# A change to a kernel

A Trainium2 kernel in raw Bass. Each change is traced through the code before it is run; then its result is given, and at the end why.

## The inputs

From the reference program:

~~~python
D_MODEL = 1024
BATCH = 1
SEQ = 256
DEPTH = 2
EPS = 1e-6
ATT_HEAD_DIM = 64
ATT_WIDTH = D_MODEL // 2
ATT_HEADS = ATT_WIDTH // ATT_HEAD_DIM
Q_BLOCK = 128
POOL_WIDTH = D_MODEL // 4
POOL_WINDOWS = (2, 4, 8, 16)
POOL_GROUPS = len(POOL_WINDOWS)
POOL_GROUP_DIM = POOL_WIDTH // POOL_GROUPS
SSM_WIDTH = D_MODEL - ATT_WIDTH - POOL_WIDTH
SSM_GROUP_CH = 16
SSM_GROUPS = SSM_WIDTH // SSM_GROUP_CH
SSM_STATE = 64
IN_COLS = 3 * ATT_WIDTH + ATT_HEADS + POOL_WIDTH + SSM_WIDTH
IN_SPLITS = (ATT_WIDTH, 2 * ATT_WIDTH, 3 * ATT_WIDTH, 3 * ATT_WIDTH + ATT_HEADS,
             3 * ATT_WIDTH + ATT_HEADS + POOL_WIDTH)
PEER_HEADS = 8
PEER_KEYS = 128
PEER_EXPERTS = PEER_KEYS * PEER_KEYS
PEER_QDIM = 256
PEER_HALF = PEER_QDIM // 2
PEER_TOPK = 16
PEER_CHUNK = 128
kernel_name = 'hybrid_fox_pool_s5_peer'
_drawn_inputs = setup_inputs
def setup_inputs(seed: int = 0) -> dict:
    key = jax.random.key(seed)
    ks = jax.random.split(key, 26)
    L, D = DEPTH, D_MODEL
    f32 = jnp.float32
    def nrm(k, shape, scale):
        return jax.random.normal(k, shape, f32) * scale
    def gain(k, shape):
        return 1.0 + 0.05 * jax.random.normal(k, shape, f32)
    n_idx = jnp.arange(SSM_STATE, dtype=f32)
    return {
        'x': nrm(ks[0], (BATCH, SEQ, D), 1.0),
        'norm1_g': gain(ks[1], (L, D)),
        'w_in': nrm(ks[2], (L, D, IN_COLS), D ** -0.5),
        'f_bias': jax.random.uniform(ks[3], (L, ATT_HEADS), f32, 1.0, 5.0),
        'q_gain': gain(ks[4], (L, ATT_HEAD_DIM)),
        'k_gain': gain(ks[5], (L, ATT_HEAD_DIM)),
        'pool_w': nrm(ks[6], (L, POOL_GROUPS, POOL_GROUP_DIM, POOL_GROUP_DIM), POOL_GROUP_DIM ** -0.5),
        'pool_scale': gain(ks[7], (L, POOL_WIDTH)),
        'ssm_a_re': -0.5 + 0.01 * jax.random.normal(ks[8], (L, SSM_GROUPS, SSM_STATE), f32),
        'ssm_a_im': math.pi * n_idx + 0.01 * jax.random.normal(ks[9], (L, SSM_GROUPS, SSM_STATE), f32),
        'ssm_log_dt': jax.random.uniform(ks[10], (L, SSM_GROUPS), f32, math.log(1e-3), math.log(1e-1)),
        'ssm_b_re': nrm(ks[11], (L, SSM_GROUPS, SSM_STATE, SSM_GROUP_CH), (2 * SSM_GROUP_CH) ** -0.5),
        'ssm_b_im': nrm(ks[12], (L, SSM_GROUPS, SSM_STATE, SSM_GROUP_CH), (2 * SSM_GROUP_CH) ** -0.5),
        'ssm_c_re': nrm(ks[13], (L, SSM_GROUPS, SSM_GROUP_CH, SSM_STATE), 0.5),
        'ssm_c_im': nrm(ks[14], (L, SSM_GROUPS, SSM_GROUP_CH, SSM_STATE), 0.5),
        'ssm_d': gain(ks[15], (L, SSM_WIDTH)),
        'glu_w': nrm(ks[16], (L, SSM_WIDTH, SSM_WIDTH), SSM_WIDTH ** -0.5),
        'glu_b': nrm(ks[17], (L, SSM_WIDTH), 0.01),
        'out_norm_g': gain(ks[18], (L, D)),
        'w_out': nrm(ks[19], (L, D, D), D ** -0.5),
        'norm2_g': gain(ks[20], (L, D)),
        'peer_wq': nrm(ks[21], (L, D, PEER_HEADS * PEER_QDIM), D ** -0.5),
        'peer_keys': nrm(ks[22], (L, PEER_HEADS, 2, PEER_KEYS, PEER_HALF), PEER_HALF ** -0.5),
        'peer_u': nrm(ks[23], (L, PEER_EXPERTS, D), D ** -0.5),
        'peer_v': nrm(ks[24], (L, PEER_EXPERTS, D), PEER_HEADS ** -0.5),
    }
def setup_inputs(seed=0):
    import zlib
    import numpy as np
    out = dict(_drawn_inputs(seed))
    spreads = {}
    factors = {'ssm_a_re': 6.416, 'glu_b': 5.617}
    for name, (base, spread) in spreads.items():
        noise = np.random.default_rng([zlib.crc32(name.encode()), seed]).standard_normal(out[name].shape)
        drawn = base * np.exp(spread * noise) if base else spread * noise
        out[name] = __import__('jax').numpy.asarray(drawn.astype(out[name].dtype))
    for name, factor in factors.items():
        out[name] = (out[name] * factor).astype(out[name].dtype)
    return out
~~~

## The kernel

This version passes the check below. Parts that the changes do not touch are left out, as marked.

~~~python
from contextlib import ExitStack
import numpy as np
import concourse.bass as bass
from concourse import mybir
F32 = mybir.dt.float32
U32 = mybir.dt.uint32
ALU = mybir.AluOpType
ACT = mybir.ActivationFunctionType
AX = mybir.AxisListType
P = 128
D = 1024
KD = D // P
SEQ = 256
TILES = SEQ // P
# ... lines 15 to 17 left out
HEADS, DH = 8, 64
PAIRS = HEADS // 2
WINDOWS = (2, 4, 8, 16)
GROUPS, STATE, GCH = 16, 64, 16
SB = GROUPS * STATE // P
BCH = 2 * GCH
PH, KEYS, TOPK = 8, 128, 16
EXPERTS = KEYS * KEYS
PICKS = PH * TOPK
# ... lines 27 to 44 left out
for _name, _w in (("g1", 8), ("qg", 1), ("kg", 1), ("pscale", 2), ("dskip", 2), ("glub", 2), ("og", 8),
                  ("fbias", 1), ("wf", KD * HEADS), ("gluw", 512), ("poolw", 256), ("cre", SB * BCH),
                  ("cim", SB * BCH), ("g2", D)):
# ... lines 48 to 52 left out
for _name, _w in (("are", SB), ("aim", SB), ("ldt", SB), ("bre", SB * BCH), ("bim", SB * BCH)):
    TAB[_name] = (_at, _at + _w)
    _at += _w
TAB_W = _at
# ... lines 57 to 74 stand in the diff
ROUTES = tuple((f"route{h}",) for h in range(1, PH))
def script():
    order = [("mix", s, 0) if type(s) is str else ("mix",) + s for s in MIX0]
    for n in range(STEPS):
        if n == 0:
            rows = [(0, r) for r in ROUTES] + [(1, r) for r in MIX1]
        else:
            rows = [(n + 1, r) for r in MIX + ROUTES] if n + 1 < STEPS else []
# ... lines 83 to 124 left out
def trunk(nc, x, consts, small, tabs, weights, experts, out):
    ctx = ExitStack()
    with ctx:
        def sb(name, shape, dt=F32):
            return ctx.enter_context(nc.sbuf_tensor(name, shape, dt))
        def sem(name):
            return ctx.enter_context(nc.semaphore(name))
# ... lines 132 to 134 left out
        ring = sb("ring", [P, 2, CHUNK_W])
        slot = sb("slot", [P, SLOTS, 2 * D])
        xs = sb("xs", [P, TILES, D])
        h2 = sb("h2", [P, 2, D])
        hT = sb("hT", [P, KD, P])
        W = [sb(f"work{i}", [P, D]) for i in range(4)]
        rot = sb("rot", [P, 2, SB, P])
        carry = sb("carry", [P, 2, SB])
        base = sb("base", [P, 24, SB])
        bT = sb("bT", [P, 2, 2, P])
        ncim = sb("ncim", [P, SB * BCH])
        ogq = sb("ogq", [P, 2])
        hglub = sb("hglub", [P, 2])
# ... lines 148 to 154 stand in the diff
        V = sb("V", [P, TILES, HEADS * DH])
        cT = sb("cT", [P, SEQ])
        def fg_(n):
            where = slot[0:HEADS, 0, :] if n == 1 else W[2][0:HEADS, :]
            return where[:, 0:5 * P].rearrange("p (a b) -> p a b", a=5)
        def qk_(n):
            return (slot[:, 1, 0:D], slot[:, 1, D:2 * D]) if n == 1 else (W[1][:, :], W[0][:, :])
        def turning(n):
            return ring[:, 1, 0:D] if n == 0 else W[2][:, :]
        def u_at(n):
            return PB[:, 3, 0:256] if n == 1 else PX[:, 0, 0:256]
        def p_at(n):
# ... lines 167 to 176 stand in the diff
        rB = sb("rB", [P, 3, P])
        st = sb("st", [P, 8])
        ssqk = sb("ssqk", [P, 3, 16])
        qTs = W[2][:, 0:512].rearrange("p (a b) -> p a b", a=2)
        sc = W[2][:, 512:1024].rearrange("p (a b) -> p a b", a=2)
        cand = W[3][:, 0:768].rearrange("p (a b) -> p a b", a=3)
        sc2 = W[3][:, 768:1024]
# ... lines 184 to 192 left out
        gate = sb("gate", [P, 2, PICKS])
# ... lines 194 to 196 left out
        PX = ctx.enter_context(nc.psum_tensor("PX", [P, 2, 512], F32))
        PB = ctx.enter_context(nc.psum_tensor("PB", [P, 4, 512], F32))
# ... lines 199 to 210 left out
        S = {name: sem(name) for name in names}
# ... lines 212 to 216 left out
        def s_(name, rows=P):
            a, b = SMALL[name]
            return sml[0:rows, a:b]
        def t_(name):
# ... lines 221 to 227 stand in the diff
                if kind == "open":
                    opened(a, b)
                elif kind == "close":
                    closed(a, b)
                elif a in pieces:
                    pieces[a](b)
                elif a.rstrip("0123456789") in pieces:
                    pieces[a.rstrip("0123456789")](b, int(a.lstrip("abcdefghijklmnopqrstuvwxyz")))
        def rotate(tt, lag, link, scratch, sizes):
            for m in sizes:
                if m == 1:
                    lag(tt(rot[:, 0, :, 0], base[:, 9, :], ones[:, 0:SB], ALU.add))
                    link(tt(rot[:, 1, :, 0], base[:, 11, :], ones[:, 0:SB], ALU.mult))
                er = rot[:, 0, :, m - 1:m].to_broadcast([P, SB, m])
                ei = rot[:, 1, :, m - 1:m].to_broadcast([P, SB, m])
                lo = [rot[:, r, :, 0:m] for r in range(2)]
                hi = [rot[:, r, :, m:2 * m] for r in range(2)]
                t = [scratch[:, i * 512:i * 512 + SB * m].rearrange("p (a b) -> p a b", a=SB) for i in range(2)]
                lag(tt(t[0], lo[1], ei, ALU.mult))
                lag(tt(t[1], lo[1], er, ALU.mult))
                lag(tt(hi[0], lo[0], er, ALU.mult))
                lag(tt(hi[1], lo[0], ei, ALU.mult))
                lag(tt(hi[0], hi[0], t[0], ALU.subtract))
                link(tt(hi[1], hi[1], t[1], ALU.add))
        block = ctx.enter_context(nc.Block())
        @block.sync
        def _(sp):
            sp.dma_start(cst[:, :], consts).then_inc(S["cst_in"], 16)
            sp.dma_start(xs[:, 0, :], x[0]).then_inc(S["x_in0"], 16)
            sp.dma_start(tabp[:, :], tabs[0]).then_inc(S["tab_in"], 16)
            sp.dma_start(sml[:, :], small[0]).then_inc(S["small_in0"], 16)
            for i in range(CH_ROUTE):
                sp.dma_start(slot[:, i, :], weights[0, i, :, 0:KD * 256]).then_inc(chunk_in[i], 16)
                if i == 1:
                    sp.dma_start(xs[:, 1, :], x[1]).then_inc(S["x_in1"], 16)
            for c, (n, i) in enumerate(RING):
                if n == 1 and RING[c - 1][0] == 0:
                    sp.wait_ge(S["rot_ready"], 1)
                    sp.wait_ge(S["bT_ready"], 1)
                    sp.dma_start(tabp[:, :], tabs[1]).then_inc(S["tab_in"], 16)
                if n == 2 and RING[c - 1][0] == 1:
# ... lines 269 to 275 stand in the diff
                sp.dma_start(ring[:, c % 2, 0:w], weights[n // TILES, i, :, 0:w]).then_inc(S[f"ring_in{c % 2}"], 16)
            for n in range(2, STEPS):
                for half in range(2):
                    cols = slice(half * 512, half * 512 + 512)
                    sp.wait_ge(S["drained"], 2 * n + half + 1)
                    sp.dma_start(out[n - 2, :, cols], xs[:, n % 2, cols]).then_inc(S["out_written"], 16)
            sp.wait_ge(S["out_written"], 64)
        @block.gpsimd
        def _(pool):
# ... lines 285 to 289 left out
            def lag(ins):
# ... lines 291 to 323 left out
            R, Pr, Pi = b(8), b(9), b(11)
            def exp_start(l):
                pool.wait_ge(S["tab_in"], 16 * (l + 1))
                if l:
                    pool.wait_ge(S["states_ready"], TILES)
# ... lines 329 to 355 left out
            def coefficients(l):
                pool.tensor_copy(b(10), b(8)).then_inc(S["doubled"], 1)
# ... lines 358 to 360 left out
                link(tt(b(13), b(13), Pi, ALU.add))
                link(tt(b(12), b(12), Pr, ALU.add))
# ... lines 363 to 366 left out
                link(tt(b(16), b(16), b(17), ALU.add))
# ... lines 368 to 370 left out
                link(tt(b(17), b(18), b(23), ALU.mult))
                link(pool.tensor_scalar(b(20), R, 1.0, None, ALU.add))
# ... lines 373 to 380 stand in the diff
                q = [b_bar_(l)[:, i * 256:i * 256 + 256] for i in range(4)]
                link(tt(v4(q[0]), v4(t_("bre")), cre, ALU.mult))
# ... lines 383 to 386 left out
                tt(q[2], q[2], q[3], ALU.add).then_inc(S["bbar_ready"], 1)
            def tab(n, part):
                l = n // TILES
                if part == 0:
                    exp_start(l)
                elif part == 1:
# ... lines 393 to 399 left out
                elif part in (5, 6, 7):
                    if l:
                        rotate(tt, lag, link, W[1], ((1, 2, 4, 8, 16), (32,), (64,))[part - 5])
                    if part == 7 and l:
                        pool.tensor_copy(base[:, 21, :], Pr).then_inc(S["rot_ready"], 1)
            run(dict(tab=tab), gather, lambda n, quad: None)
        @block.scalar
        def _(act):
# ... lines 408 to 413 left out
            def told(ins, name):
                counts[name] = counts.get(name, 0) + 1
                ins.then_inc(S[name], 1)
                act.wait_ge(S[name], counts[name])
            act.wait_ge(S["cst_in"], 16)
            def rms(n, ready, count, col, sumsq, done):
# ... lines 420 to 422 left out
                told(act.activation(st[:, col + 1:col + 2], st[:, col:col + 1], ACT.Sqrt,
                               bias=eps), done)
            def normA(n):
                if n == TILES:
                    act.wait_ge(S["rot_ready"], 2)
                if n < TILES:
# ... lines 429 to 431 left out
            def dt(n):
                l = n // TILES
                act.wait_ge(S["tab_in"], 16 * (l + 1))
# ... lines 435 to 459 stand in the diff
                act.wait_ge(S["chunk_used"], uses(n, CH_K + 1))
                if n >= 2:
                    act.wait_ge(S["y_psum"], n + 1)
                b = qk_banks(n)[0]
                told(act.activation(qk_(n)[0], PB[:, b:b + 2, :].rearrange("p a b -> p (a b)"), ACT.Square,
# ... lines 465 to 480 stand in the diff
                    if h >= 0:
                        evict(n, h)
                for h in (2 * i, 2 * i + 1):
                    if h < HEADS:
                        H = HEADS * n + h
                        act.wait_ge(S["nmax_ready"], H + 1)
                        if H >= 2:
                            act.wait_ge(S["probT_psum"], H - 1)
                        told(act.activation(prob[:, h % 2, 0:w], PX[:, h % 2, 0:w], ACT.Exp,
                                            bias=att_s[:, 0, h:h + 1], accum_out=att_s[:, 1, h:h + 1]), "exp_ready")
            def pool_(n):
                act.wait_ge(S["pool_psum"], n + 1)
                told(act.copy(h2[:, n % 2, 512:768], PB[:, 3, 0:256]), "pool_ready")
            def sq(n):
                act.wait_ge(S["attT_ready"], n + 1)
                link(act.activation(W[1][:, 0:512], h2[:, n % 2, 0:512], ACT.Square, scale=(HEADS * DH) ** -0.5))
                act.wait_ge(S["mixT_ready"], n + 1)
                link(act.activation(W[1][:, 512:768], h2[:, n % 2, 768:1024], ACT.Square, scale=1 / 16))
                act.wait_ge(S["s_ready"], n + 1)
                told(act.activation(W[1][:, 768:1024], sT[:, :, :].rearrange("p a b -> p (a b)"), ACT.Square,
                               scale=1 / 64), "sq_ready")
            def merge(n):
                act.wait_ge(S["norm_psum"], n + 1)
                told(act.activation(rB[:, :, :].rearrange("p a b -> p (a b)"), PB[:, 0, 0:3 * P], ACT.Sqrt,
                               bias=eps), "norm_rms")
            def x1_(n):
                rms(n, "x1_ready", n + 1, 2, "sumsq_x1", "rms_x1")
            def h2T(n):
# ... lines 509 to 512 left out
            def rp(n, h=0):
                R = PH * n + h
                act.wait_ge(S["qT_psum"], R + 1)
                if R >= 2:
                    act.wait_ge(S["chunk_used"], uses((R - 2) // PH, CH_ROUTE + (R - 2) % PH))
                told(act.copy(qTs[:, h % 2, :], PB[:, 2 + h % 2, 0:256]), "qTs_ready")
            def route(n, h):
                R = PH * n + h
                act.wait_ge(S["chunk_used"], uses(n, CH_ROUTE + h))
                if R >= 2:
                    act.wait_ge(S["routed"], R - 1)
# ... lines 524 to 526 left out
                act.wait_ge(S["top_ready"], R + 1)
                told(act.activation(bs[:, 1, :], bs[:, 0, :], ACT.Exp, bias=rs[:, 0:1],
                               accum_out=rs[:, 1:2]), "gexp_ready")
            def weigh(n, quad):
                G = QUADS * n + quad
                act.wait_ge(S["arg_ready"], G + 1)
                act.activation(ge[:, 4, G % 2, :], ge[:, 2, G % 2, :], ACT.Tanh,
                               scale=GELU_S).then_inc(S["tanh_ready"], 1)
                act.wait_ge(S["w_ready"], G + 1)
                for i in range(GRP - ((n, quad) in BY_VECTOR)):
                    d = by_tensor(GRP * G + i)
                    if d >= DIAGS:
# ... lines 539 to 545 stand in the diff
            chain = [0]
            def link(ins):
                chain[0] += 1
# ... lines 549 to 551 left out
            def told(ins, name):
                counts[name] = counts.get(name, 0) + 1
                ins.then_inc(S[name], 1)
                dve.wait_ge(S[name], counts[name])
            def tt(o, a, b, op):
                return dve.tensor_tensor(o, a, b, op)
            def lag(ins):
# ... lines 559 to 562 left out
            def inverse(n):
                dve.wait_ge(S["tab_in"], 16 * (n // TILES + 1))
                lag(tt(base[:, 22, :], t_("are"), t_("are"), ALU.mult))
# ... lines 566 to 575 stand in the diff
                if n == TILES:
                    dve.wait_ge(S["bT_psum"], 2)
                dve.wait_ge(S["rms_x"], n + 1)
                link(dve.reciprocal(st[:, 4:5], st[:, 1:2]))
                told(dve.tensor_scalar(W[0][:, :], xs[:, n % 2, :], st[:, 4:5], None, ALU.mult), "xn_ready")
            def normT(n):
                if n % TILES == 0:
                    dve.wait_ge(S[f"small_in{n // TILES}"], 16)
                for half in range(2):
                    dve.wait_ge(S["xT_psum"], 2 * n + half + 1)
# ... lines 586 to 604 stand in the diff
                link(dve.scalar_tensor_tensor(fg[:, 4, :], fg[:, 0, :], 0.0, fg[:, 3, :], ALU.min, ALU.subtract))
                told(dve.tensor_tensor_scan(cT[0:HEADS, t * P:t * P + P], ones[0:HEADS, :], fg[:, 4, :],
                                            cT[0:HEADS, P - 1:P] if t else 0.0, ALU.mult, ALU.add), "c_ready")
            w3 = [w[:, :].rearrange("p (a b) -> p a b", a=SB) for w in W]
            cos_, sin_ = rot[:, 0, :, :], rot[:, 1, :, :]
            def bu(n):
                dve.wait_ge(S["rot_ready"], n // TILES + 1)
                dve.wait_ge(S["bu_psum"], n + 1)
                drive = PB[:, :, :].rearrange("p j (f r t) -> p r (j f) t", f=2, r=2)
# ... lines 614 to 618 left out
            def scan(n):
# ... lines 620 to 622 left out
                for r in range(2):
                    for b in range(SB):
                        part = W[r][:, b * P:b * P + P]
                        ins = dve.tensor_tensor_scan(part, base[:, 20, b:b + 1].to_broadcast([P, P]), part,
                                                     carry[:, r, b:b + 1] if n % TILES else 0.0, ALU.mult, ALU.add)
                link(ins)
            def back(n):
# ... lines 630 to 633 left out
            def back_im(n):
                link(tt(w3[1], w3[1], cos_, ALU.mult))
                link(tt(w3[0], w3[0], sin_, ALU.mult))
                link(tt(w3[1], w3[1], w3[0], ALU.add))
                link(dve.tensor_copy(carry[:, 0, :], w3[3][:, :, P - 1]))
# ... lines 639 to 656 stand in the diff
            def qkn(n):
                b = qk_banks(n)[0]
                dve.wait_ge(S["qksq_ready"], n + 1)
                told(dve.tensor_reduce(ssqk[:, 0, :], qk_(n)[0].rearrange("p (a b) -> p a b", a=16), AX.X,
                                  ALU.add), "qkss_ready")
                dve.wait_ge(S["qkrms_ready"], n + 1)
                link(dve.reciprocal(ssqk[:, 2, :], ssqk[:, 1, :]))
                told(tt(qk_(n)[1].rearrange("p (a b) -> p a b", a=16),
                   PB[:, b:b + 2, :].rearrange("p c (a b) -> p (c a) b", a=8),
                   ssqk[:, 2, :].unsqueeze(2).to_broadcast([P, 16, DH]), ALU.mult), "qkn_ready")
            def qkT(n):
                t = n % TILES
                dve.wait_ge(S["qkT_psum"], n + 1)
                qp, kp = (b.rearrange("p (a b) -> p a b", a=PAIRS) for b in qk_banks(n)[1:])
                for o in range(2):
                    r = slice(64 * o, 64 * o + 64)
                    link(dve.tensor_scalar(qTz[r, t, :, o, :], qp[r], s_("qg")[r], DH ** -0.5, ALU.mult, ALU.mult))
                told(dve.tensor_scalar(kT[:, :, t * P:t * P + P], kp, s_("kg"), None, ALU.mult), "qkT_ready")
            def norm_prob(n, h):
                w = P * (n % 2 + 1)
                dve.wait_ge(S["exp_ready"], HEADS * n + h + 1)
# ... lines 678 to 695 stand in the diff
                    ins = dve.tensor_scalar(h2[:, n % 2, 768 + pr * P:768 + pr * P + P],
                                            PB[:, 3, 256 + pr * P:256 + pr * P + P],
                                            s_("pscale")[:, pr:pr + 1], None, ALU.mult)
                told(ins, "mixT_ready")
            def merge(n):
                dve.wait_ge(S["norm_rms"], n + 1)
                link(dve.reciprocal(rB[:, :, :], rB[:, :, :]))
                for k in range(KD):
                    src, g, sec = ((h2[:, n % 2, k * P:k * P + P], s_("og")[:, k:k + 1], 0) if k < 4 else
                                   (h2[:, n % 2, 768 + (k - 4) * P:768 + (k - 3) * P], s_("og")[:, k:k + 1], 1) if k < 6
                                   else (sT[:, k - 6, :], ogq[:, k - 6:k - 5], 2))
                    ins = dve.scalar_tensor_tensor(W[0][:, k * P:k * P + P], src, g, rB[:, sec, :], ALU.mult, ALU.mult)
                told(ins, "merged_ready")
            def x1_(n):
                dve.wait_ge(S["chunk_used"], uses(n, CH_OUT + 3))
                x1 = xs[:, n % 2, :]
# ... lines 712 to 734 left out
            def route(n, h):
                l = n // TILES
                R = PH * n + h
                dve.wait_ge(S["sc_ready"], R + 1)
# ... lines 739 to 760 left out
                dve.wait_ge(S["gexp_ready"], R + 1)
# ... lines 762 to 764 left out
            def drain(n):
# ... lines 766 to 768 left out
                for half in range(2):
                    x_half = xs[:, n % 2, half * 512:half * 512 + 512]
                    told(tt(x_half, x_half, acc[:, half, :], ALU.add), "drained")
            def ge_(i, G):
                return ge[:, i, G % 2, :]
            def dots(n, quad):
                G = QUADS * n + quad
                d, sq, arg, dg = (ge_(i, G) for i in range(4))
# ... lines 777 to 784 left out
                link(dve.tensor_scalar(sq, sq, GELU_C, 1.0, ALU.mult, ALU.add))
                told(tt(arg, sq, d, ALU.mult), "arg_ready")
            def weigh(n, quad):
                G = QUADS * n + quad
# ... lines 789 to 792 left out
                told(dve.scalar_tensor_tensor(w, ge_(4, G), 1.0, ge_(3, G), ALU.add, ALU.mult), "w_ready")
                if (n, quad) in BY_VECTOR:
                    E = GRP * G + GRP - 1
                    if by_vector(E):
# ... lines 797 to 804 stand in the diff
            def chunk(n, i):
                if in_slot(n, i):
# ... lines 807 to 810 left out
                return ring[:, c % 2, :]
# ... lines 812 to 815 left out
            def normT(n):
                if n == 0:
                    pe.wait_ge(S["cst_in"], 16)
                if n == 1:
                    pe.wait_ge(S["up_ready"], 1)
                    pe.wait_ge(S["fx_ready"], 1)
                pe.wait_ge(S["xn_ready"], n + 1)
                for k in range(KD):
                    ins = pe.transpose(PX[:, k // 4, (k % 4) * P:(k % 4) * P + P], W[0][:, k * P:k * P + P], ident)
                    if k % 4 == 3:
                        ins.then_inc(S["xT_psum"], 1)
# ... lines 827 to 833 stand in the diff
                        ins = pe.matmul(u_at(n)[:, hf * P:hf * P + P], c[:, k, hf * P:hf * P + P], hT_(n)[:, k, :],
                                        start=(k == 0), stop=(k == KD - 1))
                used(ins)
            def pf(n):
# ... lines 838 to 844 stand in the diff
                used(ins)
                wf = s_("wf").rearrange("p (k c) -> p k c", k=KD)
                for k in range(KD):
                    ins = pe.matmul(f_at(n), wf[:, k, :], hT_(n)[:, k, :], start=(k == 0), stop=(k == KD - 1))
                ins.then_inc(S["pf_psum"], 1)
            def turn_b(n):
                pe.wait_ge(S["bbar_ready"], n // TILES + 1)
# ... lines 852 to 855 left out
                for hf in range(2):
# ... lines 857 to 861 left out
            def bu(n):
                pe.wait_ge(S["uT_ready"], n + 1)
                pe.wait_ge(S["bT_ready"], n // TILES + 1)
                if n:
                    pe.wait_ge(S["sc_ready"], PH * n)
                else:
                    pe.wait_ge(S["v_ready"], 1)
                    pe.wait_ge(S["qkT_ready"], 1)
                for hf in range(2):
                    for r in range(2):
                        for j in range(4):
                            rows = slice(BCH * j, BCH * j + BCH)
                            ins = pe.matmul(PB[:, j, (2 * hf + r) * P:(2 * hf + r + 1) * P], bT[rows, hf, r, :],
                                            uT[rows, n % 2, hf, :], start=True, stop=True)
                ins.then_inc(S["bu_psum"], 1)
# ... lines 877 to 884 stand in the diff
                    ins = pe.matmul(PB[:, bank, (i % 2) * 256:(i % 2) * 256 + 256], hT_(n)[:, k, :], c[:, k, :],
                                    start=(k == 0), stop=(k == KD - 1))
# ... lines 887 to 897 stand in the diff
            def glu(n):
                pe.wait_ge(S["z_ready"], n + 1)
# ... lines 900 to 914 stand in the diff
                    ins = pe.transpose(o, qk_(n)[1][:, i * P:i * P + P], ident)
                ins.then_inc(S["qkT_psum"], 1)
            def logits(n, h):
                t, w = n % TILES, P * (n % TILES + 1)
                H = HEADS * n + h
                o = PX[:, h % 2, 0:w]
                if h == 0:
                    pe.wait_ge(S["qkT_ready"], n + 1)
                    pe.wait_ge(S["c_ready"], n + 1)
                    if n:
                        pe.wait_ge(S["sig_ready"], n + 1)
                if H >= 2 and h >= 2:
                    pe.wait_ge(S["exp_ready"], H - 1)
                one = ident[:, h:h + 1]
# ... lines 929 to 931 left out
                pe.matmul(PX[:, h % 2, t * P:t * P + P], ident, c_("mask"), start=False,
                          stop=True).then_inc(S["logits_psum"], 1)
            def turn(n, h):
                H = HEADS * n + h
                if h == 0:
# ... lines 937 to 945 stand in the diff
                t = n % TILES
                if h == 0:
                    pe.wait_ge(S["v_ready"], n + 1)
                pe.wait_ge(S["probT_ready"], H + 1)
                o = PB[DH * (h % 2):DH * (h % 2) + DH, 2, (h // 2) * P:(h // 2) * P + P]
                for b in range(t + 1):
                    ins = pe.matmul(o, V[:, b, h * DH:(h + 1) * DH], probT[:, h % 2, b * P:b * P + P],
                                    start=(b == 0), stop=(b == t))
                ins.then_inc(S["pv_psum"], 1)
            def att(n, i):
                before = [h for h in (2 * i - 2, 2 * i - 1) if h >= 0]
                for h in before:
                    turn(n, h)
                for h in (2 * i, 2 * i + 1):
                    if h < HEADS:
                        logits(n, h)
                for h in before:
                    pv(n, h)
            def pool_(n):
# ... lines 965 to 975 stand in the diff
                    o = PB[64 * (g % 2):64 * (g % 2) + 64, 3, (g // 2) * P:(g // 2) * P + P]
                    pe.matmul(o, up[:, t, g * 64:g * 64 + 64], band[:, g, :], start=True, stop=False)
                    ins = pe.matmul(o[:, 0:16], up[:, 0, g * 64:g * 64 + 64], edge[:, g, :], start=False, stop=True)
                ins.then_inc(S["pool_psum"], 1)
            def mixp(n):
                pe.wait_ge(S["pool_ready"], n + 1)
                for pr in range(2):
                    ins = pe.matmul(PB[:, 3, 256 + pr * P:256 + pr * P + P], s_("poolw")[:, pr * P:pr * P + P],
                                    h2[:, n % 2, 512 + pr * P:512 + pr * P + P], start=True, stop=True)
                ins.then_inc(S["mix_psum"], 1)
            def merge(n):
# ... lines 987 to 992 left out
            def out_(n, i):
# ... lines 994 to 996 left out
                for k in (2 * i, 2 * i + 1):
                    for half in range(2):
                        ins = pe.matmul(PX[:, half, :], W[0][:, k * P:k * P + P],
                                        c[:, (k % 2) * D + half * 512:(k % 2) * D + half * 512 + 512],
                                        start=(k == 0), stop=(k == KD - 1))
                used(ins)
            def h2T(n):
# ... lines 1004 to 1006 left out
                for k in range(KD):
                    ins = pe.transpose(PB[:, k // 4, (k % 4) * P:(k % 4) * P + P], h2[:, n % 2, k * P:k * P + P], ident)
                    if k % 4 == 3:
                        ins.then_inc(S["h2T_psum"], 1)
            def rp(n, h=0):
# ... lines 1012 to 1018 stand in the diff
                    for k in range(KD):
                        ins = pe.matmul(PB[:, 2 + h % 2, i * P:i * P + P], c[:, k, i * P:i * P + P], hT[:, k, :],
                                        start=(k == 0), stop=(k == KD - 1))
                ins.then_inc(S["qT_psum"], 1)
            def route(n, h):
                pe.wait_ge(S["qTs_ready"], PH * n + h + 1)
                raw = chunk(n, CH_ROUTE + h)
                for i in range(2):
                    ins = pe.matmul(PB[:, 2 + h % 2, 256 + i * P:256 + i * P + P], qTs[:, h % 2, i * P:i * P + P],
# ... lines 1028 to 1053 left out
            run(dict(normT=normT, u=u, pf=pf, bT=turn_b, bu=bu, qkv=qkv, y=y_, glu=glu, qkT=qkT, att=att, pool=pool_,
                     mixp=mixp, merge=merge, out=out_, h2T=h2T, rp=rp, route=route), lambda n, quad: None, close)
# ... lines 1056 to 1152 left out
~~~

## The check

Each version is built for the chip and then run in the instruction-level simulator with its race detector on. The run must end, and the outputs must be finite and agree with the reference within bounds. A version can fail by a data race, a semaphore race, a deadlock, NaN or inf, wrong values, a read of memory that it has not written, or a refusal by the build. The simulator fills memory that was never written with NaN and refuses most reads of bytes that still belong to an earlier tile. The race detector takes semaphore waits and drains, with what follows from them, as order. Queue order serves between TensorE's matmuls and transposes, except in the row-tile case below; on another engine it does not order a compute instruction's write after an earlier compute instruction's read, whatever the distance. It also counts as data races, when nothing orders them, two engines on one PSUM bank and 32-partition quadrant, reads included; two matmuls from different row tiles of one tiling mode into one bank and quadrant; and two Pool instructions in which different Q7 cores both read or both write the same 16 partitions, the cores being counted from each operand's start partition. A wait on an engine's compute instruction covers its earlier compute instructions. Most reads of SBUF or PSUM bytes last written under another tensor's name are refused, padding included.

## Change 1, to the kernel above

~~~diff
--- before.py
+++ after.py
@@ -57,18 +57,22 @@
 CHUNKS = 20
 CH_SSM, CH_POOL, CH_Q, CH_K, CH_V, CH_OUT, CH_ROUTE = 0, 1, 2, 4, 6, 8, 12
 CHUNK_W = KD * 256 + 256
-MIX = (("normA",), ("normT",), ("u",), ("pf",), ("bu",), ("qkv0", "scan"), ("qkv1", "backA"),
-       ("qkv2", "backB"), ("y", "qkv3"), ("glu", "qkv4", "qkn"), ("qkv5",), ("qkT",),
-       ("att0", "pool"), ("att1", "mixp"), ("att2",), ("att3",), ("att4", "sq"), ("merge",), ("out0",), ("out1",),
-       ("out2",), ("out3", "x1"), ("h2T", "rp"), ("route0",))
+MIX = (("normA",), ("normT",), ("u", "uT"), ("pf", "gate", "cum"), ("bu",), ("qkv0", "scan"),
+       ("qkv1", "backA"), ("qkv2", "backB"), ("y", "z", "qkv3"), ("glu", "qkv4", "qkn"), ("qkv5",),
+       ("qkT", "v"), ("att0", "max0", "nrm0", "pool"), ("att1", "max1", "nrm1", "mixp"),
+       ("att2", "max2", "nrm2"), ("att3", "max3", "nrm3"), ("att4", "attT", "sq"), ("merge",), ("out0",),
+       ("out1",), ("out2",), ("out3", "x1"), ("h2T", "rp"), ("route0",))
 MIX0 = ("dt", "inverse", "tab0", "tab1", "tab2", "tab3", "tab4",
-        "normA", "normT", "u", "pf", ("normA", 1), "qkv0", "qkv1", ("normT", 1), "rotate", "qkv2", "qkv3",
-        "qkn", "qkv4", "qkv5", "bT", "qkT", "bu", "att0", ("u", 1), "scan", "att1", ("pf", 1),
-        "backA", "att2", "pool", "backB", "att3", "mixp", "att4", ("qkv0", 1), "y", ("qkv1", 1), ("qkv2", 1),
-        "glu", ("qkv3", 1), "sq", "merge", ("qkn", 1), ("qkv4", 1), ("qkv5", 1), "out0", "out1", ("qkT", 1),
-        "out2", "out3", "x1", "h2T", "rp", "route0")
-MIX1 = (("bu",), ("scan",), ("backA",), ("backB",), ("y",), ("glu", "pool", "dt", "inverse"), ("att0",),
-        ("att1", "mixp"), ("att2", "tab0"), ("att3", "tab1"), ("att4", "sq", "tab2"), ("merge", "tab3"),
+        "normA", "normT", "u", "uT", "pf", "gate", "cum", ("normA", 1), "qkv0", "qkv1", ("normT", 1),
+        "rotate0", "qkv2", "qkv3", "qkn", "rotate1", "qkv4", "qkv5", "bT", "qkT", "v", "bu", "att0", "pool",
+        "max0", "scan", "mixp", "nrm0", "att1", ("u", 1), "backA", "max1", ("qkv0", 1), "backB", "nrm1",
+        ("uT", 1), "att2", "max2", "y", "nrm2", "z", ("qkv1", 1), "att3", "max3", "glu", "nrm3", "att4",
+        "attT", ("pf", 1), "sq", ("gate", 1), "merge", ("cum", 1), ("qkv2", 1), ("qkv3", 1), ("qkn", 1),
+        ("qkv4", 1), "out0", "out1", "out2", ("qkT", 1), "out3", ("qkv5", 1), "x1", ("v", 1), "h2T", "rp",
+        "route0")
+MIX1 = (("bu",), ("scan",), ("backA",), ("backB",), ("y", "z"), ("glu", "pool", "dt", "inverse"),
+        ("att0", "max0", "nrm0"), ("att1", "max1", "nrm1", "mixp"), ("att2", "max2", "nrm2", "tab0"),
+        ("att3", "max3", "nrm3", "tab1"), ("att4", "attT", "sq", "tab2"), ("merge", "tab3"),
         ("out0",), ("out1",), ("out2",), ("out3", "x1"), ("h2T", "rp"), ("route0",), ("route1",),
         ("route2", "tab4"), ("route3", "tab5"), ("route4", "tab6"), ("route5", "tab7"), ("route6", "bT"),
         ("route7",))
@@ -148,7 +152,8 @@
         uT = sb("uT", [P, TILES, 2, P])
         sT = sb("sT", [P, 2, P])
         hT1 = h2[:, 1, :].rearrange("p (a b) -> p a b", a=KD)
-        gl = W[2][:, 0:768].rearrange("p (a b c) -> p a b c", a=3, b=2)
+        def gl_(n):
+            return (ring[:, 1, D:D + 768] if n == 0 else W[2][:, 0:768]).rearrange("p (a b c) -> p a b c", a=3, b=2)
         up = sb("up", [P, TILES, 256])
         qTz = sb("qTz", [P, TILES, PAIRS, 2, P])
         kT = sb("kT", [P, PAIRS, SEQ])
@@ -167,10 +172,14 @@
             return PB[:, 3, 0:256] if n == 1 else PX[:, 1, 0:256]
         def f_at(n):
             return PB[0:HEADS, 3, 256:384] if n == 1 else PX[0:HEADS, 1, 256:384]
+        def y_at(n):
+            return PB[:, 3, :] if n == 0 else PX[:, 0, :]
+        def turned(n, h):
+            return PB[:, 0, h % 2 * P:h % 2 * P + P] if n == 0 else PB[:, h % 2, :]
         def hT_(n):
             return hT1 if n == 1 else hT
         def qk_banks(n):
-            return (1, PB[:, 0, :], PB[:, 3, :]) if n == 1 else (0, PB[:, 3, :], PX[:, 1, :])
+            return (1, PB[:, 0, :], PB[:, 1, :]) if n == 1 else (0, PB[:, 3, :], PX[:, 1, :])
         prob = W[2][:, 0:512].rearrange("p (a b) -> p a b", a=2)
         probT = W[2][:, 512:1024].rearrange("p (a b) -> p a b", a=2)
         att_s = sb("att_s", [P, 3, HEADS])
@@ -221,7 +230,7 @@
             a, b = TAB[name]
             return tabp[:, a:b]
         def b_bar_(l):
-            return W[0] if l else W[1]
+            return W[0] if l else ring[:, 1, 0:D]
         ident, ones, eps = c_("ident"), c_("ones"), c_("eps")
         def run(pieces, opened, closed):
             for kind, a, b in ORDER:
@@ -269,7 +278,7 @@
                     sp.wait_ge(S["routed"], 2 * PH)
                     sp.dma_start(sml[:, :], small[1]).then_inc(S["small_in1"], 16)
                 if c == 1:
-                    sp.wait_ge(S["states_ready"], 1)
+                    sp.wait_ge(S["s_ready"], 1)
                 if c >= 2:
                     sp.wait_ge(S["chunk_used"], uses(*RING[c - 2]))
                 w = CHUNK_W if i >= CH_ROUTE else KD * 256
@@ -373,8 +382,6 @@
             def b_bar(l):
                 if l:
                     pool.wait_ge(S["rms_x1"], TILES)
-                else:
-                    pool.wait_ge(S["qkss_ready"], 1)
                 cre = b(16).rearrange("p (j f) -> p f j", f=2).unsqueeze(3).to_broadcast([P, 2, 4, BCH])
                 cim = b(17).rearrange("p (j f) -> p f j", f=2).unsqueeze(3).to_broadcast([P, 2, 4, BCH])
                 v4 = lambda a: a.rearrange("p (f j c) -> p f j c", f=2, j=4)
@@ -435,25 +442,28 @@
                 if l:
                     act.wait_ge(S["bT_ready"], 1)
                 told(act.activation(base[:, 0, :], t_("ldt"), ACT.Exp), "dt_ready")
-            def pf(n):
+            def gate(n):
+                act.wait_ge(S["pf_psum"], n + 1)
+                told(act.copy(up[:, n % 2, :], p_at(n)), "up_ready")
+            def cum(n):
                 act.wait_ge(S["fx_ready"], n + 1)
                 fg = fg_(n)
                 link(act.activation(fg[:, 1, :], fg[:, 0, :], ACT.Abs))
                 link(act.activation(fg[:, 2, :], fg[:, 1, :], ACT.Exp, scale=-1.0))
                 told(act.activation(fg[:, 3, :], fg[:, 2, :], ACT.Ln, bias=ones[0:HEADS, 0:1]), "ln_ready")
-                act.wait_ge(S["pf_psum"], n + 1)
-                told(act.copy(up[:, n % 2, :], p_at(n)), "up_ready")
             def turn_b(n):
                 l = n // TILES
                 act.wait_ge(S["bT_psum"], l + 1)
                 told(act.copy(bT[:, :, :, :].rearrange("p a b c -> p (a b c)"), PB[:, 0, :]), "bT_ready")
-            def y(n):
+            def z(n):
                 act.wait_ge(S["garg_ready"], n + 1)
+                gl = gl_(n)
                 told(act.activation(gl[:, 1, :, :], gl[:, 0, :, :], ACT.Tanh, scale=GELU_S), "gtanh_ready")
             def glu(n):
                 act.wait_ge(S["glu_psum"], n + 1)
+                gl = gl_(n)
                 for hf in range(2):
-                    ins = act.activation(gl[:, 1, hf, :], PX[:, 0, 256 + hf * P:256 + hf * P + P], ACT.Tanh,
+                    ins = act.activation(gl[:, 1, hf, :], y_at(n)[:, 256 + hf * P:256 + hf * P + P], ACT.Tanh,
                                          scale=0.25, bias=hglub[:, hf:hf + 1])
                 told(ins, "sig_ready")
             def qkn(n):
@@ -465,16 +475,16 @@
                                scale=DH ** -0.5), "qksq_ready")
                 act.wait_ge(S["qkss_ready"], n + 1)
                 told(act.activation(ssqk[:, 1, :], ssqk[:, 0, :], ACT.Sqrt, bias=eps), "qkrms_ready")
-            def qkT(n):
+            def v(n):
                 act.wait_ge(S["chunk_used"], uses(n, CH_V + 1))
                 told(act.copy(V[:, n % 2, :], PB[:, qk_banks(n)[0] + 2, :]), "v_ready")
             def evict(n, h):
                 H = HEADS * n + h
                 w = P * (n % 2 + 1)
-                act.wait_ge(S["probT_psum"], H + 1)
+                act.wait_ge(S["probT_psum"], H + 2 - h % 2 if n == 0 else H + 1)
                 if H >= 2:
                     act.wait_ge(S["pv_psum"], H - 1)
-                told(act.copy(probT[:, h % 2, 0:w], PB[:, h % 2, 0:w]), "probT_ready")
+                told(act.copy(probT[:, h % 2, 0:w], turned(n, h)[:, 0:w]), "probT_ready")
             def att(n, i):
                 w = P * (n % 2 + 1)
                 for h in (2 * i - 2, 2 * i - 1):
@@ -539,7 +549,7 @@
                         act.wait_ge(S["expert_done"], d - DIAGS + 1)
                     act.activation(diag[:, d % DIAGS, :], ident, ACT.Copy,
                                    scale=ge[:, 5, G % 2, i:i + 1]).then_inc(S["diag_ready"], 1)
-            run(dict(dt=dt, normA=normA, pf=pf, bT=turn_b, y=y, glu=glu, qkn=qkn, qkT=qkT, att=att, pool=pool_, sq=sq,
+            run(dict(dt=dt, normA=normA, gate=gate, cum=cum, bT=turn_b, z=z, glu=glu, qkn=qkn, v=v, att=att, pool=pool_, sq=sq,
                      merge=merge, x1=x1_, h2T=h2T, rp=rp, route=route), lambda n, quad: None, weigh)
         @block.vector
         def _(dve):
@@ -566,10 +576,13 @@
                 link(tt(base[:, 23, :], t_("aim"), t_("aim"), ALU.mult))
                 link(tt(base[:, 23, :], base[:, 22, :], base[:, 23, :], ALU.add))
                 told(dve.reciprocal(base[:, 23, :], base[:, 23, :]), "inverse_ready")
-            def rotate_(n):
-                dve.wait_ge(S["doubled"], 1)
-                rotate(tt, lag, link, W[3], (1, 2, 4, 8, 16, 32, 64))
-                told(dve.tensor_copy(base[:, 21, :], base[:, 9, :]), "rot_ready")
+            def rotate_(n, part):
+                if part == 0:
+                    dve.wait_ge(S["doubled"], 1)
+                    rotate(tt, lag, link, W[3], (1, 2, 4, 8, 16))
+                else:
+                    rotate(tt, lag, link, W[3], (32, 64))
+                    told(dve.tensor_copy(base[:, 21, :], base[:, 9, :]), "rot_ready")
             def normA(n):
                 if n < TILES:
                     dve.wait_ge(S[f"x_in{n}"], 16)
@@ -586,19 +599,21 @@
                     g = s_("g1")[:, 4 * half:4 * half + 4].unsqueeze(2).to_broadcast([P, 4, P])
                     told(tt(hT_(n)[:, 4 * half:4 * half + 4, :], PX[:, half, :].rearrange("p (a b) -> p a b", a=4), g,
                        ALU.mult), "hT_ready")
-            def u(n):
+            def u_out(n):
                 if n % TILES == 0:
                     link(dve.tensor_scalar(ncim[:, :], s_("cim"), -1.0, None, ALU.mult))
                     link(dve.tensor_scalar(ogq[:, :], s_("og")[:, 6:8], 0.25, None, ALU.mult))
                     link(dve.tensor_scalar(hglub[:, :], s_("glub"), 0.5, None, ALU.mult))
                 dve.wait_ge(S["chunk_used"], uses(n, CH_SSM))
                 told(dve.tensor_copy(uT[:, n % 2, :, :].rearrange("p a b -> p (a b)"), u_at(n)), "uT_ready")
-            def pf(n):
-                t = n % TILES
+            def gate_(n):
                 dve.wait_ge(S["pf_psum"], n + 1)
                 fg = fg_(n)
                 told(dve.tensor_scalar(fg[:, 0, :], f_at(n), s_("fbias", HEADS), None,
                                   ALU.add), "fx_ready")
+            def cum(n):
+                t = n % TILES
+                fg = fg_(n)
                 if n == 0:
                     dve.wait_ge(S["zeroed"], 1)
                 dve.wait_ge(S["ln_ready"], n + 1)
@@ -639,18 +654,23 @@
                 told(dve.tensor_copy(carry[:, 1, :], w3[1][:, :, P - 1]), "states_ready")
             def y_(n):
                 dve.wait_ge(S["y_psum"], n + 1)
+                gl = gl_(n)
                 y = gl[:, 2, :, :]
                 for hf in range(2):
                     ins = dve.scalar_tensor_tensor(gl[:, 2, hf, :], uT[:, n % 2, hf, :], s_("dskip")[:, hf:hf + 1],
-                                                   PX[:, 0, hf * P:hf * P + P], ALU.mult, ALU.add)
+                                                   y_at(n)[:, hf * P:hf * P + P], ALU.mult, ALU.add)
                 link(ins)
                 link(tt(gl[:, 0, :, :], y, y, ALU.mult))
                 link(dve.tensor_scalar(gl[:, 0, :, :], gl[:, 0, :, :], GELU_C, 1.0, ALU.mult, ALU.add))
                 told(tt(gl[:, 0, :, :], gl[:, 0, :, :], y, ALU.mult), "garg_ready")
+            def z(n):
+                gl = gl_(n)
+                y = gl[:, 2, :, :]
                 dve.wait_ge(S["gtanh_ready"], n + 1)
                 told(dve.scalar_tensor_tensor(gl[:, 0, :, :], gl[:, 1, :, :], 1.0, y, ALU.add,
                                          ALU.mult), "z_ready")
             def glu(n):
+                gl = gl_(n)
                 dve.wait_ge(S["sig_ready"], n + 1)
                 told(dve.scalar_tensor_tensor(sT[:, :, :], gl[:, 1, :, :], 1.0, gl[:, 0, :, :], ALU.add,
                                          ALU.mult), "s_ready")
@@ -678,18 +698,18 @@
                 link(dve.reciprocal(att_s[:, 2, h:h + 1], att_s[:, 1, h:h + 1]))
                 told(dve.tensor_scalar(prob[:, h % 2, 0:w], prob[:, h % 2, 0:w], att_s[:, 2, h:h + 1], None,
                                   ALU.mult), "prob_ready")
-            def att(n, i):
+            def biggest(n, i):
                 w = P * (n % 2 + 1)
-                heads = [h for h in (2 * i, 2 * i + 1) if h < HEADS]
-                for h in heads:
+                for h in (2 * i, 2 * i + 1):
                     dve.wait_ge(S["logits_psum"], HEADS * n + h + 1)
                     told(dve.tensor_reduce(att_s[:, 0, h:h + 1], PX[:, h % 2, 0:w], AX.X, ALU.max,
                                       negate=True), "nmax_ready")
-                for h in heads:
-                    norm_prob(n, h)
-                if not heads:
-                    dve.wait_ge(S["pv_psum"], HEADS * (n + 1))
-                    told(dve.tensor_copy(h2[:, n % 2, 0:512], PB[:, 2, :]), "attT_ready")
+            def norm_pair(n, i):
+                norm_prob(n, 2 * i)
+                norm_prob(n, 2 * i + 1)
+            def attT(n):
+                dve.wait_ge(S["pv_psum"], HEADS * (n + 1))
+                told(dve.tensor_copy(h2[:, n % 2, 0:512], PB[:, 2, :]), "attT_ready")
             def mixp(n):
                 dve.wait_ge(S["mix_psum"], n + 1)
                 for pr in range(2):
@@ -797,8 +817,9 @@
                         dve.wait_ge(S["added"], by_vector(E))
                     dve.scalar_tensor_tensor(xs[:, n % 2, :], slot[:, E % SLOTS, D:2 * D], w[:, GRP - 1:GRP],
                                              xs[:, n % 2, :], ALU.mult, ALU.add).then_inc(S["added"], 1)
-            run(dict(inverse=inverse, rotate=rotate_, normA=normA, normT=normT, u=u, pf=pf, bu=bu, scan=scan, backA=back, backB=back_im, y=y_,
-                     glu=glu, qkn=qkn, qkT=qkT, att=att, mixp=mixp, merge=merge, x1=x1_, route=route,
+            run(dict(inverse=inverse, rotate=rotate_, normA=normA, normT=normT, uT=u_out, gate=gate_, cum=cum,
+                     bu=bu, scan=scan, backA=back, backB=back_im, y=y_, z=z, glu=glu, qkn=qkn, qkT=qkT,
+                     max=biggest, nrm=norm_pair, attT=attT, mixp=mixp, merge=merge, x1=x1_, route=route,
                      drain=drain), dots, weigh)
         @block.tensor
         def _(pe):
@@ -827,7 +848,7 @@
             def u(n):
                 pe.wait_ge(S["hT_ready"], 2 * n + 2)
                 if n == 1:
-                    pe.wait_ge(S["rot_in_done"], 1)
+                    pe.wait_ge(S["mixT_ready"], 1)
                 c = by_k(chunk(n, CH_SSM))
                 for hf in range(2):
                     for k in range(KD):
@@ -838,7 +859,7 @@
                 if n % TILES == 0:
                     pe.wait_ge(S[f"small_in{n // TILES}"], 16)
                 if n == 1:
-                    pe.wait_ge(S["uT_ready"], 2)
+                    pe.wait_ge(S["sig_ready"], 1)
                 c = by_k(chunk(n, CH_POOL))
                 for k in range(KD):
                     ins = pe.matmul(p_at(n), hT_(n)[:, k, :], c[:, k, :], start=(k == 0), stop=(k == KD - 1))
@@ -877,8 +898,13 @@
             def qkv(n, i):
                 if n >= 2 and i == 0:
                     pe.wait_ge(S["rot_in_done"], n + 1)
-                if n == 1 and i % 2 == 0:
-                    pe.wait_ge(S[("probT_ready", "attT_ready", "mixT_ready")[i // 2]], HEADS if i == 0 else 1)
+                if n == 1 and i == 0:
+                    pe.wait_ge(S["rot_in_done"], 1)
+                if n == 1 and i == 2:
+                    pe.wait_ge(S["attT_ready"], 1)
+                if n == 1 and i == 4:
+                    pe.wait_ge(S["up_ready"], 2)
+                    pe.wait_ge(S["fx_ready"], 2)
                 bank = qk_banks(n)[0] + i // 2
                 c = by_k(chunk(n, CH_Q + i))
                 for k in range(KD):
@@ -887,11 +913,13 @@
                 used(ins)
             def y_(n):
                 pe.wait_ge(S["states_ready"], n + 1)
+                if n == 0:
+                    pe.wait_ge(S["uT_ready"], 2)
                 xr, xi = (W[i][:, :].rearrange("p (j f t) -> p j f t", j=4, f=2) for i in (3, 1))
                 for hf in range(2):
                     for j in range(4):
                         b = 4 * hf + j
-                        o = PX[BCH * j:BCH * j + BCH, 0, hf * P:hf * P + P]
+                        o = y_at(n)[BCH * j:BCH * j + BCH, hf * P:hf * P + P]
                         pe.matmul(o, s_("cre")[:, b * BCH:(b + 1) * BCH], xr[:, j, hf, :], start=True, stop=False)
                         ins = pe.matmul(o, ncim[:, b * BCH:(b + 1) * BCH], xi[:, j, hf, :], start=False, stop=True)
                 ins.then_inc(S["y_psum"], 1)
@@ -900,15 +928,14 @@
                 gw = s_("gluw").rearrange("p (k c) -> p k c", k=2)
                 for hf in range(2):
                     for k in range(2):
-                        ins = pe.matmul(PX[:, 0, 256 + hf * P:256 + hf * P + P], gw[:, k, hf * P:hf * P + P],
-                                        gl[:, 0, k, :], start=(k == 0), stop=(k == 1))
+                        ins = pe.matmul(y_at(n)[:, 256 + hf * P:256 + hf * P + P], gw[:, k, hf * P:hf * P + P],
+                                        gl_(n)[:, 0, k, :], start=(k == 0), stop=(k == 1))
                 ins.then_inc(S["glu_psum"], 1)
             def qkT(n):
                 pe.wait_ge(S["qkn_ready"], n + 1)
                 pe.wait_ge(S["up_ready"], n + 1)
                 pe.wait_ge(S["fx_ready"], n + 1)
                 if n == 1:
-                    pe.wait_ge(S["v_ready"], 2)
                     pe.wait_ge(S["norm_rms"], 1)
                 for i in range(8):
                     o = qk_banks(n)[1 + i // 4][:, (i % 4) * P:(i % 4) * P + P]
@@ -937,9 +964,9 @@
                     pe.wait_ge(S["rot_in_done"], n + 1)
                 pe.wait_ge(S["prob_ready"], H + 1)
                 if h >= 2:
-                    pe.wait_ge(S["probT_ready"], H - 1)
+                    pe.wait_ge(S["probT_ready"], H - h % 2 if n == 0 else H - 1)
                 for b in range(n % TILES + 1):
-                    ins = pe.transpose(PB[:, h % 2, b * P:b * P + P], prob[:, h % 2, b * P:b * P + P], ident)
+                    ins = pe.transpose(turned(n, h)[:, b * P:b * P + P], prob[:, h % 2, b * P:b * P + P], ident)
                 ins.then_inc(S["probT_psum"], 1)
             def pv(n, h):
                 H = HEADS * n + h
@@ -965,11 +992,7 @@
                 t = n % TILES
                 pe.wait_ge(S["up_ready"], n + 1)
                 pe.wait_ge(S["qkT_ready"], n + 1)
-                if n == 0:
-                    pe.wait_ge(S["up_ready"], 2)
-                    pe.wait_ge(S["fx_ready"], 2)
-                else:
-                    pe.wait_ge(S["rot_in_done"], n + 1)
+                pe.wait_ge(S["rot_in_done"], n + 1)
                 band = c_("band").rearrange("p (g t) -> p g t", g=4)
                 edge = c_("prev" if t else "first").rearrange("p (g t) -> p g t", g=4)
                 for g in range(4):
@@ -1012,7 +1035,9 @@
                 R = PH * n + h
                 if h == 0:
                     pe.wait_ge(S["h2T_ready"], 2 * n + 2)
-                elif R > 1:
+                elif R == 1:
+                    pe.wait_ge(S["v_ready"], 2)
+                else:
                     pe.wait_ge(S["sc_ready"], R - 1)
                 c = by_k(chunk(n, CH_ROUTE + h))
                 for i in range(2):
~~~

### Trace

1. The diff, in its order.
- Schedules `MIX`, `MIX0`, `MIX1`: new pieces `uT`, `gate`, `cum`, `z`, `v`, `max`, `nrm`, `attT`, `rotate0/1`; much of `MIX0` moves.
- `gl` becomes `gl_(n)`: ring slot 1, columns D..D+768, for n=0.
- `y_at`: PB bank 3 for n=0, else PX bank 0. `turned`: PB bank 0 for n=0. `qk_banks(1)`: last entry PB1.
- `b_bar_(0)` moves from W[1] to `ring[:, 1, 0:D]`, and the `qkss_ready` wait goes.
- The c==1 ring DMA waits `s_ready`, not `states_ready`.
- ACT: `pf` splits into `gate` (copies `p_at`) and `cum`; `y` becomes `z`; `qkT` becomes `v`; the `evict` count changes.
- DVE: `rotate_` has parts; `u_out`, `gate_`, `cum`, `z`, `biggest`, `norm_pair`, `attT` are split out; run() dicts follow.
- PE: waits in `u`, `pf`, `qkv`, `y_`, `qkT`, `turn`, `pool_`, `rp`.

2. Names. `rotate0` is not a key, so it strips to `rotate` with part 0, and `rotate_(n, part)` takes it. `max0` to `max3` reach `biggest`, `nrm0` to `nrm3` reach `norm_pair`. An engine without a key skips the piece, and every printed key has a matching function.

3. Ring slot 1 in tile 0. Pool writes `b_bar_(0)` in columns 0:1024, and `gl_(0)` uses 1024:1792. `CHUNK_W` is 2304, so both fit and they are disjoint. Could the ring DMA overwrite `gl_(0)` too soon? The last `gl_(0)` reads are in DVE `glu`, whose told is `s_ready`; the DMA waits `S["s_ready"], 1`. PE's reads of `gl_` precede `glu_psum`, hence `sig_ready`, hence `s_ready`. PE's read of b_bar precedes `bT_psum` and the state chain. This closes.

4. `turned` in tile 0. Heads 0 and 1 now share PB0, columns 0:128 and 128:256. ACT must not read while PE writes the second transpose. `evict` waits `probT_psum` at H + 2 - h % 2: head 0 gives 2, head 1 gives 2, head 2 gives 4, head 7 gives 8. The next pair's `turn` waits `probT_ready` at H - h % 2: head 2 gives 2, head 3 gives 2, head 6 gives 6. PE and ACT therefore alternate on PB0.

5. PB3 around tile 0. `pool_(0)` waits `rot_in_done` 1 and writes columns 0:256; `mixp` waits `pool_ready`; `u(1)` waits `mixT_ready` 1; `y_(0)` waits `uT_ready` 2; `glu(0)` waits `z_ready` 1, which follows DVE's read of y; `pf(1)` waits `sig_ready` 1, which follows ACT's read of the gate half; `qkv(1, 4)` waits `up_ready` 2 and `fx_ready` 2. Every new PE write into PB3 is thus guarded.

6. Could the interleaving deadlock? DVE runs bu, max0, scan, mixp, nrm0, backA, max1, backB, nrm1, uT(1), max2, y, nrm2, z, max3, glu, nrm3, attT. PE runs att0, pool, mixp, att1, u(1), qkv0(1), att2, y, qkv1(1), att3, glu, att4. `mixp` on PE needs `pool_ready`, on ACT behind exp of heads 0 and 1, which needs only max0. `uT(1)` needs u(1), behind att1, whose turns need nrm0, already past. y on PE needs backB. `glu` on PE needs `z_ready`, which needs ACT `z` after att2. Each need is met by an earlier piece; no cycle appears in the printed part.

7. The split of `pf`. PE ends it with one increment: `ins.then_inc(S["pf_psum"], 1)`, after both the `p_at(n)` and the `f_at(n)` groups. For n=0, `p_at` is `PX[:, 1, 0:256]` and `f_at` is `PX[0:HEADS, 1, 256:384]`: the same bank PX1, and both include partitions 0 to 7 (quadrant 0). The columns are disjoint, the bank and quadrant are not.
ACT `gate(0)` does `act.wait_ge(S["pf_psum"], n + 1)` and then `act.copy(up[:, n % 2, :], p_at(n))`.
DVE `gate_(0)` does `dve.wait_ge(S["pf_psum"], n + 1)` and then `dve.tensor_scalar(fg[:, 0, :], f_at(n), ...)`, told `fx_ready`.
Does anything order the two reads? Before the change, ACT `pf` began with `act.wait_ge(S["fx_ready"], n + 1)` and copied `p_at` only after the Ln, so DVE's read was complete first. Now that wait stands in `cum`, which `run` issues after `gate`. DVE `gate_` has no wait on `up_ready`.

8. Could another wait order them indirectly? ACT's instructions ahead of `gate(0)` in `MIX0` belong to `dt` and `normA(0)`; any wait there is met before `pf(0)` runs, so it cannot cover DVE's read issued after `pf_psum`. DVE's instructions ahead are `normT` and `uT`, which wait on PE and wait on no later ACT work. Both engines are released by the same `pf_psum` = 1. Nothing orders the pair.
The PSUM page of the Trainium skill states that two engines on one bank and 32-partition quadrant at once collide, reads against reads and disjoint columns included, with `PSUM_COLLISION` and wrong data. The check counts the same pair as a data race.

9. Does it recur? For n=1, `p_at` is `PB[:, 3, 0:256]` and `f_at` is `PB[0:HEADS, 3, 256:384]`: the same pattern in PB3. For n=2 and n=3, PX1 again. All four tiles have the unordered pair, and the first comes in tile 0's projection, before attention.

10. Remaining places. `qkT(1)` now writes PB0 and PB1. `qkn_ready` 2 closes the q read of PB1 and `norm_rms` 1 closes PB0. Dropping `v_ready` 2 there is harmless, since PB3 is no longer its target, and `rp` at R==1 waits `v_ready` 2 before it writes bank 3. `normT(1)` waits `up_ready` and `fx_ready` 1, so PX is clear of both reads.

11. Weighing. The added guards on ring slot 1, PB0 and PB3 hold. The fault is the loss of the `fx_ready` wait ahead of ACT's copy of `p_at`: ACT and DVE both read one PSUM bank and quadrant after the same semaphore, with no order between them. The lack of order is certain on any schedule and is met first in tile 0. The forecast is a data race from a PSUM bank conflict.

Verdict before the run: it fails with a data race (chance of passing: 4 in 100).

### Result

The version failed with a data race.

~~~text
PsumBankConflict: PSUM bank conflict (core 0): Activation READ(PX) and the earlier DVE READ(PX) both use PSUM bank 3, partitions 0-31, and nothing orders them: the earlier instruction is DVE instruction #13 and engine Activation is only synchronized with DVE instructions through #8.
Prior Instruction I-4996 : DVE TensorScalarPtr wait:S[pf_psum]>=1 out=[dt.float32@work2_set:[[1024, 8], [1, 128]]] in=[dt.float32@PX_set+768:[[1024, 8], [1, 128]], dt.float32@sml_set+24:[[2393, 8], [1, 1]]] op0=AluOpType.add reverse0=False op1=AluOpType.bypass reverse1=False apply_transpose=False is_tensor_scalar_addr=False is_scalar_tensor_tensor=False is_tensor_tensor_scan=False negate_second_output=False  update:S[fx_ready]++1
Current Instruction I-2858 : ACT TensorCopy wait:S[pf_psum]>=1 out=[dt.float32@up_set:[[512, 128], [1, 256]]] in=[dt.float32@PX_set+512:[[1024, 128], [1, 256]]]  update:S[up_ready]++1
~~~

## Trying a fix

Step 7 found it. DVE `gate_(0)` reads PX at +768, ACT `gate(0)` at +512, both after `pf_psum` 1; PX bank 1 is the message's bank 3. ACT knows DVE through #8, not #13. All four tiles need `fx_ready` before the copy, as before the split.

~~~diff
--- before.py
+++ after.py
@@ -445,4 +445,5 @@
             def gate(n):
                 act.wait_ge(S["pf_psum"], n + 1)
+                act.wait_ge(S["fx_ready"], n + 1)
                 told(act.copy(up[:, n % 2, :], p_at(n)), "up_ready")
             def cum(n):
~~~

`fx_ready` n + 1 is raised by the very DVE read that conflicts, so the copy starts after it in every tile. DVE `gate_` waits only for `pf_psum`, and its earlier pieces need no later ACT work, so no cycle arises. The wait in `cum` stays and is already met. The traced guards on ring slot 1, PB0 and PB3 look sound; a second fault in the moved schedule, behind left-out lines, is the remaining risk. Chance of passing: 85 in 100.

The patched version passed the check.

The pass confirms that DVE's read, then ACT's copy, is enough order, in the simulator; the patched version was not run on a chip. The patch cures the fault: the wait counts the conflicting DVE read. It gives up only ACT's freedom to copy `p_at(n)` without waiting for that read, and keeps the split, with the copy ahead of `cum`. The same wait in `cum` is now redundant and could go.

## Why change 1 failed

In the passing kernel, ACT `pf` began with `act.wait_ge(S["fx_ready"], n + 1)`, and that wait protected the copy. The split left it in `cum`, behind `gate`.

The deciding rule stands in the check and in the Trainium skill's PSUM page: two engines on one bank and quadrant collide, reads against reads and disjoint columns included. By that page a chip is harmed when the reads overlap (error 1004, mostly wrong data). This kernel was not run on a chip.

The trace in hindsight. Steps 7 and 8 decided it, and the message confirms their pair in tile 0.

Step 8 is false in "DVE's instructions ahead are `normT` and `uT`, which wait on PE". `inverse` and `normA(0)` also precede it, and `normA` waits on ACT's `rms_x`. Those waits come before `pf(0)`, so the conclusion stands.

Step 3 rests in part on left-out `turn_b` lines for "PE's read of b_bar precedes `bT_psum`". It also leaves `turning(0)`, the same ring columns, unchecked.

The failing run names tile 0 only. The recurrences in step 9 follow from the code, and the added wait covers them through `n + 1`, but no run shows them failing. The patched version keeps the guards of steps 3 to 6 and passes in the simulator.

To carry over. When a piece that uses PSUM on two engines is split or reordered, list every reader and writer of each bank and 32-partition quadrant, and check that every two accesses on different engines are still ordered, by a wait or by what follows from other waits or drains, even for disjoint columns and reads only.
